# A change to a kernel

A Trainium2 kernel in Tile. Each change is traced through the code before it is run; then its result is given, and at the end why.

## The inputs

From the reference program:

~~~python
D_MODEL = 1024
BATCH = 1
SEQ = 1024
DEPTH = 2
RET_HEADS = 4
RET_DK = 128
RET_DV = 128
RET_CHUNK = 128
ROPE_BASE = 10000.0
GDN_HEADS = 4
GDN_DK = 128
GDN_DV = 128
GDN_CHUNK = 64
SHORT_CONV = 4
RET_WIDTH = RET_HEADS * RET_DV
GDN_WIDTH = GDN_HEADS * GDN_DV
MIX0_OUT = RET_WIDTH + GDN_WIDTH
MIX0_SPLITS = (RET_HEADS * RET_DK, RET_HEADS * RET_DK, RET_WIDTH, RET_WIDTH,
               GDN_HEADS * GDN_DK, GDN_HEADS * GDN_DK, GDN_WIDTH, GDN_WIDTH,
               GDN_HEADS, GDN_HEADS)
MIX0_IN = sum(MIX0_SPLITS)
D_RNN = D_MODEL
LRU_BLOCKS = 8
LRU_BLOCK = D_RNN // LRU_BLOCKS
LRU_CONV = 4
LRU_C = 8.0
D_FF = ((8 * D_MODEL // 3 + 127) // 128) * 128
FFN_CONV = 3
EPS = 1e-6
N_EVEN = (DEPTH + 1) // 2
N_ODD = DEPTH // 2
kernel_name = "hybrid_retention_gdn_rglru_convffn"
~~~

The reference program's inputs, by name, type and shape:

~~~text
x: float32 [1, 1024, 1024]
norm_mix: float32 [2, 1024]
norm_ffn: float32 [2, 1024]
ret_gdn_w_in: float32 [1, 1024, 4104]
gdn_conv_w: float32 [1, 4, 1536]
gdn_a_log: float32 [1, 4]
gdn_dt_bias: float32 [1, 4]
gdn_out_gain: float32 [1, 128]
ret_gdn_w_out: float32 [1, 1024, 1024]
lru_w_in: float32 [1, 1024, 2048]
lru_conv_w: float32 [1, 4, 1024]
lru_conv_b: float32 [1, 1024]
lru_w_a: float32 [1, 8, 128, 128]
lru_b_a: float32 [1, 1024]
lru_w_x: float32 [1, 8, 128, 128]
lru_b_x: float32 [1, 1024]
lru_lambda: float32 [1, 1024]
lru_w_out: float32 [1, 1024, 1024]
ffn_w_up: float32 [2, 1024, 5632]
ffn_conv_w: float32 [2, 3, 5632]
ffn_conv_b: float32 [2, 5632]
ffn_w_down: float32 [2, 2816, 1024]
norm_final: float32 [1024]
~~~

## The kernel

This version passes the check below. Parts that the changes do not touch are left out, as marked.

~~~python
import math
from contextlib import ExitStack
from functools import partial
import numpy as np
import concourse.bacc as _bacc
import concourse.bass as bass
import concourse.tile as tile
from concourse import mybir
from concourse._compat import with_exitstack
from concourse.bass_utils import run_bass_kernel_spmd
F32 = mybir.dt.float32
F32R = mybir.dt.float32r
# ... lines 13 to 15 left out
P = 128
T = 1024
D = 1024
KT = D // P
HALF = 512
NCH = T // P
NH = 4
# ... lines 23 to 41 left out
def _constants():
# ... lines 43 to 55 left out
    lg = np.log1p(-np.exp2(-5.0 - np.arange(NH)))
    sc = 128.0 ** -0.5
    dmask = np.concatenate(
        [np.where(j >= i, np.exp(lg[h] * np.maximum(j - i, 0)), 0.0) * sc for h in range(NH)], axis=1)
    qdec = np.concatenate(
        [np.broadcast_to(np.exp(lg[h] * (idx + 1.0)) * sc, (P, P)) for h in range(NH)], axis=1)
    ktail = np.stack([np.exp(lg[h] * (P - 1 - idx)) for h in range(NH)], axis=1)
# ... lines 63 to 70 left out
RET_CD = [float(np.exp(np.log1p(-np.exp2(-5.0 - h)) * P)) for h in range(NH)]
# ... lines 72 to 77 left out
class Block:
    def __init__(self, ctx, tc, I, out, stop=None):
# ... lines 80 to 84 left out
        self.kept = pool("kept", 4)
# ... lines 86 to 133 left out
    def pp(self, both=False):
        self.npp += 1
        tag = "pc" if both and self.npp % 2 else "pp"
        return self.psum.tile([P, HALF], F32, tag=tag, name="ps")
    def pc(self):
        return self.psum.tile([P, HALF], F32, tag="pc", name="pc")
# ... lines 140 to 144 left out
    def quarter_order(self):
# ... lines 146 to 149 left out
        for h in range(NH):
# ... lines 151 to 154 left out
        for layer in range(2):
# ... lines 156 to 166 left out
            if layer == 0:
                o += [x for _ in range(2) for x in out("ffn_d0", 1)]
# ... lines 169 to 177 left out
    def prefetch(self, hold):
        while len(self.loaded) < min(hold + self.room, len(self.order)):
            self.loaded.append(next(self.loading))
# ... lines 181 to 222 left out
    def load_pair(self, s1, s2):
        nc = self.nc
        V = nc.vector
        a11, a21, sum1, sum2, a22, a12 = (self.raw() for _ in range(6))
# ... lines 227 to 255 left out
    def slot(self, n=1):
        for _ in range(n):
# ... lines 258 to 265 left out
    def step(self, lane):
        try:
            next(lane["q"][0])
# ... lines 269 to 282 left out
    def project_n(self, units, evacs, apart=False):
        for n in range(2):
            sl = slice(n * HALF, (n + 1) * HALF)
            ps = [self.pc() if apart and n else self.pp() for _ in units]
            for k in range(KT):
                c = slice(k % 4 * P, (k % 4 + 1) * P)
# ... lines 289 to 303 left out
    def norm_step(self, st, k, gain, n):
        nc = self.nc
        sl = slice(n * HALF, (n + 1) * HALF)
# ... lines 307 to 337 left out
    def norm_beside(self, st, n):
# ... lines 339 to 356 left out
        def spread():
            nc.sync.dma_start(row.rearrange("(p c) -> p c", c=4), r)
            nc.sync.dma_start(self.R[:, n * HALF:(n + 1) * HALF], row.partition_broadcast(P))
# ... lines 360 to 363 left out
    def norm_tok(self, st, w=HALF, wait=0):
        nc = self.nc
        n = w // P
        ps = self.pc()[:, 0:32 * n]
        accs = st["acc"]
        for i, acc in enumerate(accs):
            if i:
                yield from range(wait)
# ... lines 372 to 384 left out
    def norm_row(self, st, n=None, w=HALF, apart=False):
        pr = st["row"] = self.pc()
        if apart:
            st["rows"] = pr[:, 0:256], self.pc()[:, 0:256]
# ... lines 389 to 394 left out
    def norm_rest(self, st, n, gap):
        yield from self.norm_tok(st)
        yield from range(gap)
        yield from self.norm_row(st, n)
        self.has_row[n] = True
    @staticmethod
    def run(gen):
        for _ in gen:
            pass
    def steps(self, slots, gen, every=1):
        def go():
            try:
                next(gen)
# ... lines 408 to 411 left out
    def part(self, ys, name, groups, sl, each, kept=None):
        w = sl.stop - sl.start
        n, c0 = divmod(sl.start, HALF)
        for ms in groups:
            ps = {m: self.pp(both=True)[:, 0:w] for m in ms}
            for u in range(2):
                for m in ms:
                    if kept is None:
                        hi, lo = self.quarter((name + "ab"[u], m))
                    else:
                        if (u, m) not in kept:
                            kept[u, m] = self.load_kept(self.I[name + "ab"[u]][m], 4 * m + 2 * u)
                        hi, lo = kept[u, m]
                    nk = min(4, len(ys) - 4 * u)
                    for kt in range(nk):
                        c = slice(kt * P, (kt + 1) * P)
                        yh, yl = (a[:, c0:c0 + w] for a in ys[4 * u + kt][n])
                        self.mm3(ps[m], hi[:, c], lo[:, c], yh, yl, u == 0 and kt == 0, u == 1 and kt == nk - 1)
# ... lines 430 to 434 left out
    def down_norm(self, ys, name, gain, groups, then):
        self.has_row = [False, False]
        for n in range(2):
            st = {}
            self.part(ys, name, groups(n), slice(n * HALF, (n + 1) * HALF), lambda m, h: then(n, st, m, h))
# ... lines 440 to 481 left out
    def operand_steps(self, n, gain):
        V, A = self.nc.vector, self.nc.scalar
        def scaled(dst, i, j, ks=range(4)):
            for k in ks:
                c = slice(n * HALF + j * 256, n * HALF + j * 256 + 256)
# ... lines 487 to 494 left out
    def pair_operands(self, st, gain, gap):
        V = self.nc.vector
        scaled, high, low = self.operand_steps(0, gain)
        b11, b22, b12 = (self.t().rearrange("p (k c) -> p k c", k=4) for _ in range(3))
# ... lines 499 to 505 left out
        yield from self.norm_tok(st, wait=2)
# ... lines 507 to 509 left out
        yield from range(gap)
# ... lines 511 to 514 left out
        yield from w()
        put(0, b11)
        sub(b11, b12, b11)
        yield from w()
        put(1, b11)
        normal(b22, 1)
        yield from w()
        sub(b11, b22, b11)
        put(2, b11)
        yield from w()
        put(3, b22)
        sub(b12, b22, b12)
        yield from w()
# ... lines 528 to 531 left out
        yield from w()
        put(5, b21)
        yield from w()
        sub(b11, b21, b11)
        put(6, b11)
    def late_operands(self, st, gain):
        V = self.nc.vector
        scaled, high, low = self.operand_steps(1, gain)
        b11, b22, b12 = (self.t().rearrange("p (k c) -> p k c", k=4) for _ in range(3))
# ... lines 541 to 571 left out
    def pair_halves(self, layer, p, following):
        key = (f"ffn_up{layer}", p)
        first = self.qpos
# ... lines 575 to 577 left out
        self.room, self.extra[first + 6] = RING + 1, (extra[:, 0:HALF], extra[:, HALF:T])
        self.prefetch(first)
# ... lines 580 to 582 left out
        next(pair)
        self.eager = False
        q = [self.quarter(key, o, first) for o in range(7)]
        self.run(self.build)
        ps = {}
        def go(script):
            nonlocal hold
            for x in script.split():
# ... lines 591 to 599 left out
                elif x == "next":
                    self.hold = hold
                    next(following)
# ... lines 603 to 605 left out
        hold = first
        with self.tc.manual_schedule(engines={mybir.EngineType.DVE, mybir.EngineType.Activation}):
            go("0:0 0:0+ tok 0:1 0:1+ row n11 h0 n12 0:2 0:2+ l0 0:3 0:3+ t1 h1 0:4 0:4+ n22 h3 0:5 0:5+ l1")
            go("1:0 1:0+ t2 w 1:1 1:1+ h2 0:6 0:6+ l3 l2 1:3 t3 h4 1:2 1:2+ n21 1:3+ h5 w next l4 t4 h6")
            go("1:4 1:4+ w next l5 l6 w 1:5 1:5+ w 1:6 1:6+ w w")
        self.room = RING
    def pair_product(self, banks, o, quarter, n=None):
# ... lines 613 to 619 left out
        for k in range(4):
            c = slice(k * P, (k + 1) * P)
# ... lines 622 to 630 left out
        if n == 1:
            for k in range(4):
                c = slice(k * P, (k + 1) * P)
                mm(ps, hi[:, c], x[:, n, 4 + k, :], start=False, stop=k == 3)
        return ps
    def pair_sums(self, n=None):
        V, A = self.nc.vector, self.nc.scalar
        hn, w = (slice(0, 2), HALF) if n is None else (slice(n, n + 1), 256)
        dst = lambda i, j: self.halo[i][:, 4:4 + T].rearrange("p (h n c) -> p h n c", h=2, n=2)[:, hn, j, :]
        v = lambda ap: ap.rearrange("p (h c) -> p h c", c=256)
        kept = {}
        def sums(o, ps):
            if o < 3:
                kept[o] = self.kept.tile([P, HALF], F32, tag="kept", name="kept")[:, 0:w]
                A.copy(kept[o], ps)
            elif o == 6:
                A.copy(dst(1, 0), v(ps))
            else:
                i, j, k = {3: (0, 1, 2), 4: (1, 1, 1), 5: (0, 0, 0)}[o]
                V.tensor_tensor(dst(i, j), v(ps), v(kept[k]), ALU.add)
# ... lines 651 to 658 left out
    def ffn(self, layer, gain):
        nc, I = self.nc, self.I
        V, A = nc.vector, nc.scalar
# ... lines 662 to 677 left out
        def store_parts(p, y, hi):
# ... lines 679 to 686 left out
            first = slice(0, HALF)
# ... lines 688 to 696 left out
            if k < 4:
                store_split(0, v[:, :, 0], first)
                t1 = t[:, first]
                sub(t1, v[:, :, 1], v[:, :, 0])
                store(1, t1)
                store_split(1, halves(t1), slice(HALF, T))
# ... lines 703 to 707 left out
            store_split(3, v[:, :, 1], first)
# ... lines 709 to 714 left out
            if 5 in whole[c]:
                store_split(5, v[:, :, 0], slice(HALF, T))
            else:
                nc.sync.dma_start(halves(s_dram[c, place[5], k % 4]), v[:, :, 0])
        def load_set(c, o):
# ... lines 720 to 725 left out
            if c not in room:
                ts = [self.t() for _ in range(3)]
# ... lines 728 to 758 left out
        with self.tc.manual_schedule(engines={mybir.EngineType.PE}):
# ... lines 760 to 788 left out
    def final(self, ys, name):
# ... lines 790 to 799 left out
        def part(t0, w, left):
            sl = slice(t0, t0 + w)
# ... lines 802 to 806 left out
            self.part(ys, name, self.groups(1), sl, each, kept)
            return st, sl
        kept = {}
# ... lines 810 to 826 left out
    def rglru(self, gain):
        nc, I = self.nc, self.I
        V, A = nc.vector, nc.scalar
# ... lines 830 to 865 left out
        def stage_g(i):
            x, xh, xl = xr.pop(i)
            hi, lo = self.quarter(("lru_g", i))
            hs = self.t()
            th = {}
            for n in range(2):
                sl = slice(n * HALF, (n + 1) * HALF)
                for q, b in ((0, ba), (1, bx)):
                    t = u()
                    c = slice(q * P, (q + 1) * P)
                    ps = self.pc()
# ... lines 877 to 884 left out
            for n in range(2):
                sl = slice(n * HALF, (n + 1) * HALF)
# ... lines 887 to 891 left out
                V.tensor_tensor_scan(hs[:, sl], a, tx, 0.0 if n == 0 else hs[:, HALF - 1:HALF], ALU.mult, ALU.add)
            st[i] = hs
        def stage_y(i):
            hs = st.pop(i)
            unit = self.unit("lru_in", i)
            def evac(n, sl, ps):
# ... lines 898 to 900 left out
                V.tensor_tensor(hs[:, sl], g, hs[:, sl], ALU.mult)
            self.project(unit, evac)
            if i < 6:
                nc.sync.dma_start(self.y_dram[i], hs)
            return hs
# ... lines 906 to 920 left out
        hs = [stage_y(6), stage_y(7)]
        ys += [self.load_split(self.y_dram[4 + i], self.place1(i)) for i in range(2)]
        ys += [self.split(hs[i], self.place1(2 + i)) for i in range(2)]
# ... lines 924 to 942 left out
    def mix0(self, gain):
        tc = self.tc
        self.q_dram = tc.dram_tile([NCH, P, HALF], F32, name="q_dram")
        self.v_dram = tc.dram_tile([NCH, P, HALF], F32, name="v_dram")
        self.gc_dram = tc.dram_tile([NH, NCH, P], F32, name="gc_dram")
# ... lines 948 to 950 left out
        self.rv_dram = tc.dram_tile([NCH, P, HALF], F32, name="rv_dram")
        self.g_dram = tc.dram_tile([NH, P, T], F32, name="g_dram")
# ... lines 953 to 965 left out
    def _mix0(self, room):
        tc, nc, I = self.tc, self.nc, self.I
        V, A, G, PE = nc.vector, nc.scalar, nc.gpsimd, nc.tensor
        H = self.H
        ps4 = lambda ps: ps.rearrange("p (h c) -> p h c", h=4)
        hs = lambda h: slice(h * P, (h + 1) * P)
        places = {
            "w000": 4, "w001": 5, "w010": 6, "w011": 7, "q1": (8, 9), "w1": (10, 11), "w1t": (12, 13),
            "lb": 14, "tb": 16, "tt": 18, "ea": (20, 21), "junk": 22, "wab": 11,
            "qc": (4, 9), "vc": 5, "gr": 6, "es": 7, "kt": 8, "S0": 10, "S1": 11,
# ... lines 976 to 980 left out
        def tmp2(name, n=1):
            p = places[name]
            if isinstance(p, tuple):
                turn[name] = turn.get(name, 0) + 1
                p = p[turn[name] % 2]
            return slots(p, n)
# ... lines 987 to 994 left out
        hn = lambda t: t.rearrange("p (h n) -> p h n", h=NH)
        col = lambda t, h, n: t[:, h * NCH + n:h * NCH + n + 1]
        beta, gcc, ngcc, egc, ekt, cen, cdec = (small(n) for n in ("beta", "gcc", "ngcc", "egc", "ekt", "cen", "cdec"))
        wab = tmp2("wab")[:, 0:KT * 32]
        def gates():
            ab = self.t()
            for n in range(2):
                sl = slice(n * HALF, (n + 1) * HALF)
                ps = self.pp()
                for k in range(KT):
                    j = k % 4 * 32
                    PE.matmul(ps[j:j + 32, :], wab[:, k * 32:(k + 1) * 32], H[k][:, sl], start=k < 4, stop=k >= 4)
                V.tensor_tensor(ab[:, sl], ps, self.R[:, sl], ALU.mult)
            yield from range(2)
            z8 = carve(8 * NCH).rearrange("p (c n) -> p c n", c=8)
            for i in range(2):
                pt = self.pc()
                for n in range(4):
                    PE.transpose(pt[:, hs(n)], ab[:, (4 * i + n) * P:(4 * i + n + 1) * P], self.ident)
# ... lines 1014 to 1016 left out
            A.activation(hn(beta), z8[:, 0:4, :], AF.Tanh, scale=0.5)
            V.tensor_scalar(beta, beta, 0.5, 0.5, ALU.mult, ALU.add)
            V.tensor_tensor(hn(z), z8[:, 4:8, :], bc_last(self.cols_of("dt_bias"), NCH), ALU.add)
# ... lines 1020 to 1023 left out
            V.tensor_tensor(hn(g), hn(sp), bc_last(ea, NCH), ALU.mult)
            yield from range(18)
            pr = self.pc()
            PE.matmul(pr[0:32, 0:P], g, sq["tri_c"], start=True, stop=True)
            gr = carve(P)[0:32, :]
            V.tensor_copy(gr, pr[0:32, 0:P])
            nc.sync.dma_start(self.gc_dram.rearrange("h n c -> (h n) c"), gr)
            pg = self.pc()
            for i, n in enumerate(("tri_c", "tri", "rev", "half", "ones")):
                PE.matmul(pg[:, i * 32:(i + 1) * 32], sq[n], g, start=True, stop=True)
# ... lines 1034 to 1057 left out
        K, L = H[0:4], H[4:8]
        ssk, ssq = small("ssk"), small("ssq")
        rk, sb, ck, cv, irho = (small(n) for n in ("rk", "sb", "ck", "cv", "irho"))
        def a_stage(h, i):
            ts = slice(i * HALF, (i + 1) * HALF)
            c4 = slice(h * NCH + 4 * i, h * NCH + 4 * i + 4)
            e = tmp2("ea")
            nc.sync.dma_start(e, self.gc_dram[h, 4 * i:4 * i + 4, :].rearrange("n c -> (n c)").partition_broadcast(P))
            yield
            kk = self.pc()
            for c in range(4):
                x = K[h][:, (4 * i + c) * P:(4 * i + c + 1) * P]
                PE.matmul(kk[:, hs(c)], x, x, start=True, stop=True)
            V.tensor_tensor(ps4(e), bc_mid(sq["m_strict"], 4), ps4(e), ALU.subtract)
            for c in range(4):
                A.activation(e[:, hs(c)], e[:, hs(c)], AF.Exp, bias=col(gcc, h, 4 * i + c))
            junk = tmp2("junk")
            V.tensor_tensor(ps4(junk), ps4(kk), bc_mid(self.ident, 4), ALU.mult)
            V.tensor_reduce(ssk[:, c4], ps4(junk), AX.X, ALU.add)
# ... lines 1077 to 1079 left out
            for c in range(4):
                V.scalar_tensor_tensor(L[h][:, ts][:, hs(c)], kk[:, hs(c)], col(sb, h, 4 * i + c),
                                       e[:, hs(c)], ALU.mult, ALU.mult)
            for b in range(4):
                bs = slice(b * 32, (b + 1) * 32)
                nc.sync.dma_start(
                    self.l_dram.rearrange("(b m) i j -> b i m j", b=4)[b][:, 8 * h + 4 * i:8 * h + 4 * i + 4, :],
                    ps4(L[h][:, ts])[bs, :, bs])
            if i == 1:
                coefs(h)
        def coefs(h):
            c = slice(h * NCH, (h + 1) * NCH)
            G.tensor_tensor(rk[:, c], ssk[:, c], self.npow[:, 0:NCH], ALU.pow)
            V.scalar_tensor_tensor(ck[:, c], sb[:, c], -1.0, egc[:, c], ALU.mult, ALU.mult)
            V.scalar_tensor_tensor(cv[:, c], rk[:, c], 0.5, beta[:, c], ALU.mult, ALU.mult)
        def subst_load():
            lb = tmp2("lb", 2).rearrange("p (i j) -> p i j", i=32)
            nc.sync.dma_start(lb, self.l_dram)
            tb = tmp2("tb", 2).rearrange("p (i j) -> p i j", i=32)
            V.memset(tb, 0.0)
            V.memset(tmp2("tb", 2)[:, 0:1024:33], 1.0)
            tt = tmp2("tt", 2).rearrange("p (i j) -> p i j", i=32)
# ... lines 1102 to 1111 left out
            nc.sync.dma_start(self.t_dram[1], tt)
        w0s = {}
        def merge(h, i):
            bufs = []
            for q in range(2):
                key = (q, i)
                if key not in w0s:
                    w0s[key] = tmp2(f"w0{q}{i}")
                    G.memset(w0s[key], 0.0)
                for b in range(4):
                    bs = slice(b * 32, (b + 1) * 32)
                    nc.sync.dma_start(
                        ps4(w0s[key])[bs, :, bs],
                        self.t_dram[q].rearrange("(b m) i j -> b i m j", b=4)[b][:, 8 * h + 4 * i:8 * h + 4 * i + 4, :])
                bufs.append(ps4(w0s[key]))
            w0t, w0 = bufs
            l4 = ps4(L[h][:, i * HALF:(i + 1) * HALF])
            q4 = lambda ps: ps[:, 0:128].rearrange("p (c j) -> p c j", c=4)
            yield
            q = q4(self.pc())
            for c in range(4):
                for o in (0, 64):
                    lo, up = slice(o, o + 32), slice(o + 32, o + 64)
                    PE.matmul(q[lo, c, :], l4[up, c, lo], w0[up, c, up], start=True, stop=True)
            q1 = q4(tmp2("q1"))
            for o in (0, 64):
                A.copy(q1[o:o + 32], q[o:o + 32])
            yield
            a, b = q4(self.pc()), q4(self.pc())
            for c in range(4):
                for o in (0, 64):
                    lo, up = slice(o, o + 32), slice(o + 32, o + 64)
                    PE.matmul(a[lo, c, :], w0t[lo, c, lo], q1[lo, c, :], start=True, stop=True)
            for c in range(4):
                for o in (0, 64):
                    lo, up = slice(o, o + 32), slice(o + 32, o + 64)
                    PE.matmul(b[up, c, :], q1[lo, c, :], w0t[lo, c, lo], start=True, stop=True)
            w1, w1t = ps4(tmp2("w1")), ps4(tmp2("w1t"))
            A.copy(w1, w0)
            A.copy(w1t, w0t)
            for o in (0, 64):
                lo, up = slice(o, o + 32), slice(o + 32, o + 64)
                V.tensor_scalar(w1[lo, :, up], a[lo], -1.0, None, ALU.mult)
                V.tensor_scalar(w1t[up, :, lo], b[up], -1.0, None, ALU.mult)
            yield
            q8 = lambda ps: ps[0:64, 0:256].rearrange("p (c j) -> p c j", c=4)
            q = q8(self.pc())
            for c in range(4):
                PE.matmul(q[:, c, :], l4[64:128, c, 0:64], w1[64:128, c, 64:128], start=True, stop=True)
            q2 = q8(tmp2("q1"))
            A.copy(q2, q)
            yield
            a = q8(self.pc())
            for c in range(4):
                PE.matmul(a[:, c, :], w1t[0:64, c, 0:64], q2[:, c, :], start=True, stop=True)
            A.copy(l4, w1)
            V.tensor_scalar(l4[0:64, :, 64:128], a, -1.0, None, ALU.mult)
        def qnorm(h, s):
            p = self.pc()[:, 0:32 * NCH]
            self.strip_sums(p, s, True, True)
            turned = s[:, 0:32 * NCH]
            V.transpose(turned, p)
            V.tensor_scalar(irho[:, h * NCH:(h + 1) * NCH], turned[:, 0:32 * NCH:32], 4.0 * EPS, 128.0 * EPS,
                            ALU.add, ALU.mult)
        def normalise(o, eps, ydst, i):
            s = tmp2(f"osq{i}")
            A.activation(s, o, AF.Square)
            v = self.sm.tile([P, 4], F32, tag="ov", name="ov", bufs=4)
            V.tensor_reduce(v, ps4(s), AX.X, ALU.add)
            if eps is None:
                V.tensor_scalar(v, v, 1.0 / P, EPS, ALU.mult, ALU.add)
            else:
                V.scalar_tensor_tensor(v, v, 1.0 / P, eps, ALU.mult, ALU.add)
            G.tensor_tensor(v, v, self.npow[:, 0:4], ALU.pow)
            on = tmp2(f"on{i}")
            V.tensor_tensor(ps4(on), ps4(o), bc_last(v, P), ALU.mult)
            def post():
                p = self.pc()
                for h in range(4):
                    PE.transpose(p[:, hs(h)], on[:, hs(h)], self.ident)
# ... lines 1192 to 1217 stand in the diff
            if n < NCH - 1:
# ... lines 1219 to 1226 stand in the diff
                for h in range(NH):
                    PE.matmul(p[:, hs(h)], K[h][:, cs], s0[:, hs(h)], start=True, stop=True)
                for h in range(NH):
                    V.scalar_tensor_tensor(v[:, hs(h)], p[:, hs(h)], col(ck, h, n), v[:, hs(h)], ALU.mult, ALU.add)
            yield
            p = self.pc()
            for h in range(NH):
                PE.matmul(p[:, hs(h)], L[h][:, cs], v[:, hs(h)], start=True, stop=True)
            u = v
            A.copy(u, p)
            yield
            if n < NCH - 1:
                p = self.pc()
                for h in range(NH):
                    PE.matmul(p[:, hs(h)], kt[:, hs(h)], u[:, hs(h)], start=True, stop=True)
                if n == 0:
                    V.tensor_copy(s1, p)
                else:
                    for h in range(NH):
                        V.scalar_tensor_tensor(s1[:, hs(h)], s0[:, hs(h)], col(cdec, h, n), p[:, hs(h)],
                                               ALU.mult, ALU.add)
            o = self.pp()
            for h in range(NH):
                if n > 0:
# ... lines 1251 to 1256 stand in the diff
            def evac(n, sl, ps):
                V.tensor_tensor(r[:, sl], ps, cosr[:, sl], ALU.mult)
                t = tmp2("rt")
                V.tensor_tensor(t[0:64, :], ps[64:128, :], sinr[0:64, sl], ALU.mult)
                V.tensor_tensor(t[64:128, :], ps[0:64, :], sinr[64:128, sl], ALU.mult)
                G.tensor_tensor(r[:, sl], r[:, sl], t, ALU.add)
            self.project(unit, evac)
            return r
        def values(n):
            r = sts[n]["r"]
            ps = [self.pp() for _ in range(4)]
            for k0 in range(0, KT, 2):
                hold = self.qpos
                w = [self.quarter(("mix_v", k0 + d), 0, hold) for d in range(2)]
                for c0 in range(0, 4, 2):
                    for k, (hi, lo) in zip((k0, k0 + 1), w):
                        xh, xl = self.X[k][n]
                        for c in (c0, c0 + 1):
                            ts = slice(c * P, (c + 1) * P)
                            PE.matmul(ps[c], xh[:, ts], hi, start=k == 0, stop=False)
                            PE.matmul(ps[c], xl[:, ts], hi, start=False, stop=False)
                            PE.matmul(ps[c], xh[:, ts], lo, start=False, stop=k == KT - 1)
                            self.slot()
            for c in range(0, 4, 2):
                v = self.t()
                for d in range(2):
                    A.activation(v[:, d * HALF:(d + 1) * HALF], ps[c + d], AF.Copy, scale=r[:, c + d:c + d + 1])
                m = 4 * n + c
                self.after(4, lambda m=m, v=v: nc.sync.dma_start(
                    self.rv_dram[m:m + 2].rearrange("n p c -> p n c"), v.rearrange("p (n c) -> p n c", n=2)))
        def ret_half(h, i, q, k):
            n0 = 4 * i
            cs = lambda c: slice((n0 + c) * P, (n0 + c + 1) * P)
            sl = slice(i * HALF, (i + 1) * HALF)
            vt = tmp2("rvt")
            nc.sync.dma_start(ps4(vt), self.rv_dram[n0:n0 + 4, :, hs(h)].rearrange("n p c -> p n c"))
            p = self.pc()
            for c in range(4):
                PE.matmul(p[:, hs(c)], k[:, cs(c)], q[:, cs(c)], start=True, stop=True)
            sc = tmp2("rsc")
            V.tensor_tensor(ps4(sc), ps4(p), bc_mid(retc[:, hs(h)], 4), ALU.mult)
            qd = tmp2("rqd")
            G.tensor_tensor(ps4(qd), ps4(q[:, sl]), bc_mid(retc[:, HALF + h * P:HALF + (h + 1) * P], 4), ALU.mult)
            yield
            p = self.pc()
            for c in range(4):
                PE.transpose(p[:, hs(c)], k[:, cs(c)], self.ident)
            kt = tmp2("rkt")
            A.activation(kt, p, AF.Copy, scale=ktail[:, h:h + 1])
            yield
            kv = self.pc()
            for c in range(4):
                if n0 + c < NCH - 1:
                    PE.matmul(kv[:, hs(c)], kt[:, hs(c)], vt[:, hs(c)], start=True, stop=True)
            for c in range(4):
                n = n0 + c
                s0, s1 = rs[n % 4], rs[(n + 1) % 4]
                if n == 0:
                    V.tensor_copy(s1, kv[:, hs(c)])
                elif n < NCH - 1:
                    V.scalar_tensor_tensor(s1, s0, RET_CD[h], kv[:, hs(c)], ALU.mult, ALU.add)
            yield from range(2)
            o = self.pp()
            for c in range(4):
                n = n0 + c
                if n > 0:
                    PE.matmul(o[:, hs(c)], qd[:, hs(c)], rs[n % 4], start=True, stop=False)
                PE.matmul(o[:, hs(c)], sc[:, hs(c)], vt[:, hs(c)], start=n == 0, stop=True)
            normalise(o, None, self.y_dram[h][:, sl], 1)
        def together(*gens):
            gens = list(gens)
            while gens:
                for g in list(gens):
                    if next(g, self) is self:
                        gens.remove(g)
                yield from range(2)
        gdn = self.lane("gdn", 2, 0)
        warm, ps = self.t(), self.pc()
        G.memset(warm[:, 0:P], 0.0)
        for _ in range(10):
            PE.matmul(ps[:, 0:P], warm[:, 0:P], warm[:, 0:P], start=True, stop=True)
        halo3 = slots(4, 3)[:, 0:T + 4]
        G.memset(halo3[:, 0:4], 0.0)
        bufs = self.halo + [halo3]
        raws = [[self.raw() if h < 2 else self.R[:, i * HALF:(i + 1) * HALF] for i in range(2)] for h in range(3)]
        units = [[tuple(self.wsp.tile([P, HALF], F32R, tag=t, name=t) for t in ("whi", "wlo")) for _ in range(2)]
                 for _ in range(3)]
        self.loaded, self.qpos = [q for u in units for q in u], 6
        def load_w(i, c, eng):
            for h in range(3):
                eng.dma_start(raws[h][i][:, c], I["mix_in"][20 + h][:, i * HALF + c.start:i * HALF + c.stop])
        def split_w(i, c, heads=range(3)):
            for h in heads:
                raw, (hi, lo) = raws[h][i][:, c], units[h][i]
                A.copy(hi[:, c], raw)
                V.tensor_tensor(lo[:, c], raw, f32(hi[:, c]), ALU.subtract)
        first, others, whole = slice(0, P), slice(P, HALF), slice(0, HALF)
        load_w(0, first, nc.scalar)
        A.activation(warm[:, P:P + 1], warm[:, 0:1], AF.Square)
        sts = []
        for n in range(2):
            sl = slice(n * HALF, (n + 1) * HALF)
            st, src = {}, {}
            for k in range(KT):
                nc.sync.dma_start(H[k][:, sl], I["xT"][k * P:(k + 1) * P, sl])
                if n == 0 and k == 0:
                    load_w(0, others, nc.sync)
                    split_w(0, first, (0,))
                src[k] = self.norm_step(st, k, "g_mix0", n)
                if n == 0 and k == 0:
                    split_w(0, first, (1, 2))
                    split_w(0, others)
                if n == 0 and k == 3:
                    load_w(1, whole, nc.sync)
                    split_w(1, whole)
                if k:
                    self.square_step(st, k - 1, src[k - 1])
            self.square_step(st, KT - 1, src[KT - 1])
            if n == 0:
                nc.sync.dma_start(self.cols[:, self.ngain:], I["cols"][:, self.ngain:])
                nc.sync.dma_start(self.ident, I["squares"][:, 0:P])
                nc.sync.dma_start(csq, I["squares"][:, P:])
            self.steps(14 + 24 * n, self.norm_rest(st, n, 8))
            sts.append(st)
        wab3 = wab.rearrange("p (k c) -> p k c", k=KT)
        G.memset(wab, 0.0)
        raw = self.sm.tile([P, 64], F32, tag="rab", name="rab", bufs=1)
        nc.sync.dma_start(raw, I["mix_ab"])
        V.tensor_tensor(wab3[:, :, 0:8], raw.rearrange("p (k c) -> p k c", k=KT),
                        bc_last(self.cols_of("g_mix0"), 8), ALU.mult)
        self.project_n(units, [self.evac_r(b, 4) for b in bufs], True)
        self.prefetch(6)
        gdn += [gates()]
        self.step(self.lanes["gdn"])
        for h in range(3):
            conv_tail("k", h, bufs[h], H[h])
        for h in range(3):
            gdn += [together(a_stage(h, 0), a_stage(h, 1))]
        conv_head("k", 3, K[3])
        gdn += [iter(range(2)), together(a_stage(3, 0), a_stage(3, 1))]
        def subst():
            yield from range(3)
            sub = subst_load()
            yield from range(2)
            for j in range(31):
# ... lines 1402 to 1408 stand in the diff
        for h in range(NH):
            q = conv_head("q", h, None)
            nc.sync.dma_start(self.q_dram[:, :, hs(h)].rearrange("n p c -> p n c"),
                              q.rearrange("p (n c) -> p n c", n=NCH))
            q2 = slots(8 + 2 * (h % 2), 2)
            A.activation(q2, q, AF.Square)
            self.after(28, lambda h=h, q2=q2: qnorm(h, q2))
            if h % 2:
                values(h // 2)
        def gates2(heads):
            for h in heads:
                g = self.gate2(self.unit("mix_in", 12 + h))
                nc.sync.dma_start(self.g_dram[h], g)
        gates2((0, 1, 2))
        for h in range(NH):
            v = conv_head("v", h, None)
            nc.sync.dma_start(self.v_dram[:, :, hs(h)].rearrange("n p c -> p n c"),
# ... lines 1426 to 1431 stand in the diff
        ktail = carve(4)
        nc.scalar.dma_start(retc, I["retc"][:, 0:2 * HALF])
        nc.sync.dma_start(ktail, I["retc"][:, 2 * HALF:])
        cosr, sinr = (b[:, 4:4 + T] for b in self.halo)
        nc.scalar.dma_start(cosr, I["rope"][:, 0:T])
        nc.scalar.dma_start(sinr, I["rope"][:, T:2 * T])
# ... lines 1438 to 1444 stand in the diff
            k = rot_head(4 + h)
            ret += [ret_half(h, i, q, k) for i in range(2)]
        gates2((3,))
        gd = self.gate2(self.unit("mix_in", 28))
        self.flush()
        self.lanes = {}
        return gd
    def _mix0_out(self, gain, gd):
        nc, I = self.nc, self.I
        V = nc.vector
        V.tensor_scalar(self.og, self.col("out_gain", 0), 0.5, None, ALU.mult)
        order = (4, 5, 6, 0, 7, 1, 2, 3)
        places = [self.place2(i) for i in range(4)] + [self.place1(i) for i in range(4)]
        for k in range(KT):
            nc.sync.dma_start(self.H[k], I["xT"][k * P:(k + 1) * P, :])
        ys = {}
        def gate(y):
            if y < 4:
                g = self.t()
                nc.sync.dma_start(g, self.g_dram[y])
            else:
                g = gd if y == 4 else self.gate2(self.unit("mix_in", 24 + y))
            s = self.t()
            nc.sync.dma_start(s, self.y_dram[y])
            V.scalar_tensor_tensor(g, g, 0.5 if y < 4 else self.og, s, ALU.mult, ALU.mult)
            ys[y] = self.split(g, places[order.index(y)])
        for y in order:
            gate(y)
        self.down_pairs([ys[y] for y in order], "mix_out", gain)
def _units_up(w):
    n = w.shape[1] // P
    return np.ascontiguousarray(w.reshape(KT, P, n, P).transpose(2, 1, 0, 3)).reshape(n, P, KT * P)
def _units_down(name, w):
    n = w.shape[0] // P
    x = w.reshape(n, P, KT, P).transpose(2, 1, 0, 3)
    return {name + q: np.ascontiguousarray(y).reshape(KT, P, -1) for q, y in (("a", x[:, :, :4]), ("b", x[:, :, 4:]))}
def _cols(a):
    a = np.asarray(a)
    return a.reshape(-1, P).T
def _taps(w):
    w = np.asarray(w)
    return w.reshape(w.shape[0], -1, P).transpose(2, 1, 0).reshape(P, -1)
def _inputs(a):
    squares, ret, rope = _constants()
    bcast = lambda v: np.broadcast_to(np.asarray(v).reshape(1, -1), (P, v.size))
    cols = {
        "g_mix0": _cols(a["norm_mix"][0]), "g_mix1": _cols(a["norm_mix"][1]),
        "g_ffn0": _cols(a["norm_ffn"][0]), "g_ffn1": _cols(a["norm_ffn"][1]),
        "g_fin": _cols(a["norm_final"]),
        "gdn_conv": _taps(a["gdn_conv_w"][0]), "out_gain": _cols(a["gdn_out_gain"][0]),
        "a_log": bcast(a["gdn_a_log"][0]), "dt_bias": bcast(a["gdn_dt_bias"][0]),
        "lru_conv": _taps(a["lru_conv_w"][0]), "lru_cb": _cols(a["lru_conv_b"][0]),
        "lru_ba": _cols(a["lru_b_a"][0]), "lru_bx": _cols(a["lru_b_x"][0]),
        "lru_lam": _cols(a["lru_lambda"][0]),
        "ffn_conv0": _taps(a["ffn_conv_w"][0]), "ffn_cb0": _cols(a["ffn_conv_b"][0]),
        "ffn_conv1": _taps(a["ffn_conv_w"][1]), "ffn_cb1": _cols(a["ffn_conv_b"][1]),
    }
    w0 = a["ret_gdn_w_in"][0]
    wab = np.ascontiguousarray(w0[:, 4096:4104].reshape(KT, P, 8).transpose(1, 0, 2)).reshape(P, KT * 8)
    ins = {
        "xT": np.ascontiguousarray(a["x"][0].T),
        "cols": np.ascontiguousarray(np.concatenate([cols[n] for n in COLS], axis=1)),
        "squares": squares, "retc": ret, "rope": rope,
        "mix_in": _units_up(np.ascontiguousarray(w0[:, :4096])), "mix_ab": wab,
        "mix_v": np.ascontiguousarray(w0[:, 1024:1536].reshape(KT, P, HALF)),
        **_units_down("mix_out", a["ret_gdn_w_out"][0].reshape(8, P, D)[[4, 5, 6, 0, 7, 1, 2, 3]].reshape(D, D)),
        "lru_in": _units_up(a["lru_w_in"][0]), **_units_down("lru_out", a["lru_w_out"][0]),
        "lru_g": np.ascontiguousarray(np.concatenate([a["lru_w_a"][0], a["lru_w_x"][0]], axis=2)),
    }
    for l in range(2):
        ins[f"ffn_up{l}"] = _units_up(a["ffn_w_up"][l])
        w = a["ffn_w_down"][l]
        ins[f"ffn_w{l}"] = np.stack([_units_up(w[c * D:(c + 1) * D]) for c in range(2)])
        ins.update(_units_down(f"ffn_d{l}", w[2 * D:]))
    return ins
@with_exitstack
def kernel_body(ctx: ExitStack, tc: tile.TileContext, ins, out: bass.AP):
    b = Block(ctx, tc, ins, out)
    b.mix0("g_ffn0")
    b.ffn(0, "g_mix1")
# ... lines 1525 to 1540 left out
~~~

## The check

Each version is built for the chip and then run in the instruction-level simulator with its race detector on. The run must end, and the outputs must be finite and agree with the reference within bounds. A version can fail by a data race, a semaphore race, a deadlock, NaN or inf, wrong values, a read of memory that it has not written, or a refusal by the build. The simulator fills memory that was never written with NaN and refuses most reads of bytes that still belong to an earlier tile. Tile gives a tile its slot at its first write; tiles of one tag take their slots in the order in which the code first writes them, while other ready work may be reordered; a deadlock over slots is found when the kernel is built. The race detector takes semaphore waits and drains, with what follows from them, as order. Queue order serves between TensorE's matmuls and transposes, except in the row-tile case below; on another engine it does not order a compute instruction's write after an earlier compute instruction's read, whatever the distance. It also counts as data races, when nothing orders them, two engines on one PSUM bank and 32-partition quadrant, reads included; two matmuls from different row tiles of one tiling mode into one bank and quadrant; and two Pool instructions in which different Q7 cores both read or both write the same 16 partitions, the cores being counted from each operand's start partition. A wait on an engine's compute instruction covers its earlier compute instructions. Most reads of SBUF or PSUM bytes last written under another tensor's name are refused, padding included.

## Change 1, to the kernel above

~~~diff
--- before.py
+++ after.py
@@ -1192,26 +1192,30 @@
                 A.copy(s, p)
                 nc.sync.dma_start(ydst, ps4(s) if len(ydst.shape) == 3 else s)
             self.after(8, post)
-        def scan(n):
+        chunk = {}
+        def scan_load(n):
+            t = chunk[n] = {"q": tmp2("qc"), "v": spare["v"][n % 2], "gr": tmp2("gr"), "e": spare["e"][n % 2],
+                            "kt": spare["kt"][n % 2]}
+            nc.sync.dma_start(t["q"], self.q_dram[n])
+            nc.sync.dma_start(t["v"], self.v_dram[n])
+            nc.sync.dma_start(ps4(t["gr"]), self.gc_dram[:, n, :].partition_broadcast(P))
+        def scan_inside(n):
             cs = slice(n * P, (n + 1) * P)
             cn = lambda t: hn(t)[:, :, n]
-            q, v, gr, e = tmp2("qc"), tmp2("vc"), tmp2("gr"), tmp2("es")
-            nc.sync.dma_start(q, self.q_dram[n])
-            nc.sync.dma_start(v, self.v_dram[n])
-            nc.sync.dma_start(ps4(gr), self.gc_dram[:, n, :].partition_broadcast(P))
+            q, v, gr, e, kt = (chunk[n][i] for i in ("q", "v", "gr", "e", "kt"))
             V.tensor_tensor(ps4(e), ps4(gr), bc_mid(sq["m_attn"], 4), ALU.add)
             for h in range(NH):
                 A.activation(e[:, hs(h)], e[:, hs(h)], AF.Exp, bias=col(ngcc, h, n))
             for h in range(NH):
                 A.activation(gr[:, hs(h)], gr[:, hs(h)], AF.Exp, bias=col(cen, h, n))
-            yield from range(2)
-            p = self.pc()
-            for h in range(NH):
-                PE.matmul(p[:, hs(h)], K[h][:, cs], q[:, hs(h)], start=True, stop=True)
+            yield
             pv = self.pc()
             for h in range(NH):
                 PE.transpose(pv[:, hs(h)], v[:, hs(h)], self.ident)
             V.tensor_tensor(ps4(v), ps4(pv), bc_last(cn(cv), P), ALU.mult)
+            p = self.pc()
+            for h in range(NH):
+                PE.matmul(p[:, hs(h)], K[h][:, cs], q[:, hs(h)], start=True, stop=True)
             V.tensor_tensor(e, e, p, ALU.mult)
             V.tensor_tensor(q, q, gr, ALU.mult)
             yield
@@ -1219,8 +1223,12 @@
                 p = self.pc()
                 for h in range(NH):
                     PE.transpose(p[:, hs(h)], K[h][:, cs], self.ident)
-                kt = tmp2("kt")
                 V.tensor_tensor(ps4(kt), ps4(p), bc_last(cn(ekt), P), ALU.mult)
+            yield
+        def scan_state(n):
+            cs = slice(n * P, (n + 1) * P)
+            cn = lambda t: hn(t)[:, :, n]
+            q, v, e, kt = (chunk[n][i] for i in ("q", "v", "e", "kt"))
             s0, s1 = S[n % 2], S[(n + 1) % 2]
             if n > 0:
                 p = self.pc()
@@ -1251,6 +1259,23 @@
                     PE.matmul(o[:, hs(h)], q[:, hs(h)], s0[:, hs(h)], start=True, stop=False)
                 PE.matmul(o[:, hs(h)], e[:, hs(h)], u[:, hs(h)], start=n == 0, stop=True)
             normalise(o, cn(irho), self.y_dram[4:8, :, cs].rearrange("h p c -> p h c"), 0)
+            yield
+        def scans():
+            scan_load(0)
+            scan_load(1)
+            yield from range(3)
+            yield from scan_inside(0)
+            for n in range(NCH):
+                inside = scan_inside(n + 1) if n < NCH - 1 else iter(range(3))
+                for _ in scan_state(n):
+                    yield
+                    next(inside)
+                    yield
+                for _ in inside:
+                    pass
+                if n + 2 < NCH:
+                    scan_load(n + 2)
+                yield
         def rot_head(ti):
             unit = self.unit("mix_in", ti)
             r = self.t()
@@ -1402,7 +1427,7 @@
                 subst_step(*sub, j)
                 yield
             subst_store(*sub)
-            yield from range(6)
+            yield from range(10)
         gdn += [subst()]
         for h in range(NH):
             gdn += [together(merge(h, 0), merge(h, 1))]
@@ -1426,6 +1451,8 @@
                               v.rearrange("p (n c) -> p n c", n=NCH))
         self.flush()
         S = [tmp2("S0"), tmp2("S1")]
+        spare = {i: (tmp2(a), self.kept.tile([P, HALF], F32, tag="kept", name="kept"))
+                 for i, a in (("v", "vc"), ("e", "es"), ("kt", "kt"))}
         rest = slots(21, 3)
         retc = rest[:, 0:2 * HALF]
         rs = [rest[:, 2 * HALF + i * P:2 * HALF + (i + 1) * P] for i in range(4)]
@@ -1438,7 +1465,7 @@
         V.tensor_tensor(cosr, cosr, self.R, ALU.mult)
         V.tensor_tensor(sinr, sinr, self.R, ALU.mult)
         gdn = self.lane("gdn", 2, 0)
-        gdn += [iter(range(6))] + [scan(n) for n in range(NCH)]
+        gdn += [scans()]
         ret = self.lane("ret", 2, 0)
         for h in range(NH):
             q = rot_head(h)
~~~

### Trace

1. The diff, hunk by hunk.
   - Hunk 1 replaces `scan(n)` by `chunk`, `scan_load(n)` (three DMAs into `q`, `v`, `gr`) and `scan_inside(n)`. The `v` transposes now precede the `K·q` matmuls, and the lead-in `yield from range(2)` becomes one `yield`.
   - Hunk 2 takes `kt` from `chunk`, ends `scan_inside` with a `yield`, and opens `scan_state(n)`.
   - Hunk 3 gives `scan_state` a last `yield` and adds the driver `scans()`.
   - Hunk 4 lengthens a delay in `subst()` from 6 to 10.
   - Hunk 5 adds `spare`: places 5, 7, 8 plus three tiles of tag `kept`, each [128, 512] fp32.
   - Hunk 6 puts a single `scans()` in lane `gdn`.

2. Yield counts. Could `next(inside)` raise StopIteration inside a generator? `scan_inside` yields after the exponentials, after `V.tensor_tensor(q, q, gr, ALU.mult)` and at its end, which makes 3. `scan_state` yields after the `n > 0` update of `v`, after `A.copy(u, p)` and at its end, also 3. For n = 0, 3 and 6, the loop makes three `next` calls against three yields. For n = 7, `iter(range(3))` supplies three. Each `next` returns, and the `for _ in inside` loop then drains the rest. No exception arises.

3. Order of whole calls. Prologue: load(0), load(1), inside(0). Trip n = 0: state(0) interleaved with inside(1), then load(2). Trip n = 3: state(3) with inside(4), then load(5). Trip n = 5: state(5) with inside(6), then load(7). Trip n = 6: state(6) with inside(7), no load. Trip n = 7: state(7) alone. Every chunk is loaded before its inside part and has that part before its state part.

4. `q` buffers. `"qc": (4, 9)` is a tuple, so `tmp2` alternates on `turn`: load(0) takes one place, load(1) the other, and load(2) returns to chunk 0's. State(0) has by then issued its `q` matmuls into `o`. Program order therefore keeps the right contents, and Tile derives the waits from the accesses. The same holds for load(5) against state(3).

5. `v`, `e`, `kt`. `spare[...][n % 2]` gives the place to even chunks and the kept tile to odd ones. During trip n, state(n) uses parity n and inside(n+1) the other parity. Load(n+2) overwrites `v` of parity n only after state(n) has read `u = v`. First writers of the odd tiles are the DMA into `v` in load(1), the add into `e` in inside(1), and the `kt` product in inside(1). Each precedes its read. Closed.

6. Pool `kept` has 4 slots, and three are taken. Do later users starve? The three spares have their last access in the scan. `pair_sums` asks for its tiles after that, in `ffn`, so the releases do not depend on it. No new space is added, because the pool already has four bufs.

7. PSUM and states. `inside` and `state` use fresh `self.pc()` tiles, and each is evacuated before the following yield, so no `pc` is held across the interleaving. `o` comes from `self.pp()`; it is filled and handed to `normalise` in the same step. In the swapped block, `pv` is read by `v`'s multiply and `p` by `e`'s, in different tiles. `S[n % 2]` and `S[(n + 1) % 2]` are touched only by state calls, which stay sequential.

8. `gr`. Does it alternate as `q` does? The table says `"gr": 6`, a plain integer, and `tmp2` turns only when `isinstance(p, tuple)`. Both calls therefore return `slots(6, 1)`. `chunk[0]["gr"]` and `chunk[1]["gr"]` are the same 2 KiB per partition, and the diff leaves the table alone. The body of `slots` is left out; its integer argument is a place, as `slots(4, 3)[:, 0:T + 4]` shows.

9. The prologue followed on place 6:
   - load(0): `nc.sync.dma_start(ps4(t["gr"]), self.gc_dram[:, 0, :]...)` writes chunk 0's cumulative gates.
   - load(1): the same line writes `gc_dram[:, 1, :]` over them, with no reader between.
   - inside(0) reads chunk 1's gates in `V.tensor_tensor(ps4(e), ps4(gr), ...)` while its bias is `col(ngcc, h, 0)`. It then overwrites place 6 with `exp(gr + cen)`.
   - inside(1) reads those exponentials as though they were chunk 1's gates and exponentiates them again.

10. Could dependency tracking repair this? Tile orders accesses as the code writes them. It makes load(1) wait for load(0) and inside(0) wait for load(1), so the run has neither a race nor a stale-tile complaint. The order preserved is the wrong one for the data.

11. Later trips: load(2) comes after inside(1) and is read by inside(2) in trip 1. Load(3) comes after inside(2), and load(7) is read by inside(7). From chunk 2 on, `gr` is right. The damage lies in chunks 0 and 1: their `e` weights, and chunk 1's `q` used against the state. `kt` and the state do not use `gr`.

12. Does it reach the output? `o` for chunks 0 and 1 takes `e` as the stationary operand. Up to 256 of 1024 tokens of the four GDN heads can be wrong. Finite or not? Chunk 0's exponent is a difference of two chunks' sums. Chunk 1's is a value near 0 to 1 minus its own sum, which could overflow if that sum were below about -88. The printed lines do not give the gate values.

13. The delay 6 to 10 in `subst()` moves only issue slots in the lane; the later `self.flush()` drains it.

14. Forecast: the build and scheduling should go through, since yields, slots, PSUM and the kept tiles all close. The fault met on every schedule is the single place 6 loaded twice before its first reader. The result should be wrong values in the first two chunks, with overflow as a lesser possibility.

Verdict before the run: it gives wrong values (chance of passing: 4 in 100).

### Result

The version produced NaN or inf.

~~~text
NonfiniteError: dt.float32@kept_2519_set:[[512, 128], [1, 128]]_acted has 1 nonfinite elements, 0.006103515625%
~~~

## Trying a fix

Steps 8, 9 and 12 found it. The `_acted` name on `kept_2519` fits the odd `e`, the only kept tile exponentiated per head. `[[512, 128], [1, 128]]` is one such block; 1 of 16384 elements is 0.006103515625%. `scan_load(1)` must follow the last `gr` read in `scan_inside(0)`.

~~~diff
--- before.py
+++ after.py
@@ -1263,7 +1263,7 @@
         def scans():
             scan_load(0)
-            scan_load(1)
             yield from range(3)
             yield from scan_inside(0)
+            scan_load(1)
             for n in range(NCH):
                 inside = scan_inside(n + 1) if n < NCH - 1 else iter(range(3))
~~~

Place 6 is now read by chunk 0 before chunk 1's gates arrive, as the loop already does with `scan_load(n + 2)` for later chunks. No space is added, and `qc` still alternates. `inside(1)` starts only after the new load. The remaining risk is a left-out place that overlaps 5, 7 or 8 while the long-lived `spare` tiles hold data; the printed places show none, so a pass is likely. Chance of passing: 88 in 100.

The patched version passed the check.

The run confirms that taking chunk 0's last read of place 6 before `scan_load(1)` suffices in this check; the patched version was not run on a chip. It cures the fault. It gives up issuing chunk 1's `q` and `v` loads ahead of `scan_inside(0)`, although only `gr` needed to move; later prefetches stay. No run tested hunk 4's longer delay alone.

## Why change 1 failed

A location that is overwritten before its first reader loses its data, and waits that follow program order preserve that loss. The rule comes from the kernel's data order, not from a timing limit, so a chip would also compute wrong or infinite weights (not run). Before the change, each `scan(n)` loaded `gr` and read it to the end before the next `scan` was entered, so one place was enough.

The trace in hindsight. Steps 8 and 9 found the cause; the ranking in step 14 went wrong. Step 12's condition for overflow was sound in kind, but its "a value near 0 to 1" for the stale term was unsupported, because the lines that compute `cen` are left out. Step 14 then made overflow "a lesser possibility" with no bound on the gates. The printed code gave grounds to rank it higher: the first term in chunk 1 is already an exponential, so it is not negative, and `ngcc` no longer meets the gate that balances it. The message also shows a stop at a nonfinite intermediate. The gate sizes are not printed, so certainty of overflow was not available, only its precedence if it occurred.

Step 4 is also inaccurate: it says state(0) has issued its `q` matmuls into `o`, but for n = 0 that matmul is skipped by `if n > 0`. The last use of chunk 0's `q` is in `scan_inside(0)`, so the slot conclusion stands.

To carry over. When loads are hoisted ahead of their consumer, check for each buffer that the second load either goes to another place or comes after the last read of the first. If wrong data then enters an exponential whose two terms used to cancel, and nothing bounds the exponent, weigh overflow ahead of a finite mismatch.
